# A change to a kernel

A Trainium2 kernel in raw Bass. Each change is traced through the code before it is run; then its result is given, and at the end why.

## The inputs

From the reference program:

~~~python
D_MODEL = 1024
BATCH = 1
SEQ = 256
DEPTH = 1
N_META = 16
NORM_EPS = 1e-6
HG_HEADS = 8
HG_DK = D_MODEL // HG_HEADS
HG_DV = D_MODEL // HG_HEADS
HG_WIDTH = HG_HEADS * HG_DK
HG_CHUNK = 16
MLA_HEADS = 8
QK_NOPE = 128
QK_ROPE = 64
V_HEAD = 128
Q_LORA = 256
KV_LORA = 256
ROPE_THETA = 10000.0
ATTN_BLOCK = 128
FFN_HIDDEN = ((8 * D_MODEL + 3 * 256 - 1) // (3 * 256)) * 256
IN_SIZES = (HG_WIDTH, HG_WIDTH, HG_WIDTH, HG_WIDTH,
            Q_LORA, KV_LORA, QK_ROPE,
            D_MODEL, D_MODEL)
IN_COLS = sum(IN_SIZES)
DEPTH_2 = 2
D_MIX = D_MODEL
D_CONV = D_MIX // 2
CONV_WIDTH = 31
N_HEADS = 8
HEAD_DIM = 64
D_ATTN = N_HEADS * HEAD_DIM
N_IDX_HEADS = 8
IDX_DIM = 64
TOPK_MAX = 256
Q_BLOCK = 64
POS_BLOCK = 128
LN_EPS = 1e-5
IDX_SCALE = IDX_DIM ** -0.5
IDX_W_SCALE = N_IDX_HEADS ** -0.5
DEEPNORM_ALPHA = (2.0 * DEPTH_2) ** 0.25
DEEPNORM_BETA = (8.0 * DEPTH_2) ** -0.25
D_IN = sum(IN_SIZES_2)
_drawn_inputs = setup_inputs
def setup_inputs(seed=0):
    out = dict(first_inputs(seed))
    for name, value in second_inputs(seed + 1).items():
        if name != "x":
            out[name + "_2"] = value
    return out
def setup_inputs(seed=0):
    import zlib
    import numpy as np
    out = dict(_drawn_inputs(seed))
    spreads = {}
    factors = {'b_gate': 6.228,
     'lb_logits': 2.87,
     'q_a_norm_g': 4.014,
     'kv_a_norm_g': 3.595,
     'ffn_post_g': 2.691,
     'conv_b_2': 8.0,
     'conv_ln_g_2': 8.0,
     'conv_ln_b_2': 8.0,
     'post_ln_g_2': 3.706,
     'post_ln_b_2': 4.009}
    for name, (base, spread) in spreads.items():
        noise = np.random.default_rng([zlib.crc32(name.encode()), seed]).standard_normal(out[name].shape)
        drawn = base * np.exp(spread * noise) if base else spread * noise
        out[name] = __import__('jax').numpy.asarray(drawn.astype(out[name].dtype))
    for name, factor in factors.items():
        out[name] = (out[name] * factor).astype(out[name].dtype)
    return out
~~~

## The kernel

This version passes the check below. Parts that the changes do not touch are left out, as marked.

~~~python
from contextlib import ExitStack
import numpy as np
import concourse.bass as bass
from concourse import mybir
F32 = mybir.dt.float32
F32R = mybir.dt.float32r
U32 = mybir.dt.uint32
ALU = mybir.AluOpType
ACT = mybir.ActivationFunctionType
P = 128
META = 16
SEQ = 256
L = META + SEQ
D = 1024
DC = D // P
HEADS = 8
# ... lines 17 to 28 left out
DEPTH2 = 2
CONV_C = 512
CC = CONV_C // P
TAPS = 31
HD = 64
TOPK = min(256, L // 4)
ROUNDS = -(-TOPK // 8)
# ... lines 36 to 39 left out
COL2 = dict(a=0, g=512, zc=1024, q=1536, k=2048, v=2560, za=3072, qi=3584, ki=4096)
KEY_CHUNKS = [(0, 128), (128, 128), (256, 16)]
CONST = {}
_at = 0
for _name, _n in (("ident", P), ("rot", P), ("cos", L), ("sin", L), ("level", (LEVELS + 1) * P),
                  ("causal_m", META), ("causal_0", META + P), ("causal_1", L)):
# ... lines 46 to 51 left out
        at, n = CONST[name]
# ... lines 53 to 71 left out
    for name, first, rows in (("causal_m", 0, META), ("causal_0", META, P), ("causal_1", META + P, P)):
# ... lines 73 to 80 left out
for _name, _n in VEC_LIST:
    VEC[_name] = _at
    _at += _n
N_VEC = _at
TAP_COL = [N_VEC, N_VEC + TAPS * CC]
N_COLS = N_VEC + 2 * TAPS * CC
SLOTS = 3
ITEM_N = 2048
def items(name, n):
    return [(f"{name}{i}", 1) for i in range(n)]
STREAM = (items("c", 2) + [("kpe", 2)] + items("hg", 2) + items("wqb", 2) + items("wkvb", 2) + items("hg", 16)[2:]
# ... lines 92 to 99 stand in the diff
        return [(P, 0, 0, 6, P), (P, 6, 0, 5, P)]
    if item == "kpe":
# ... lines 102 to 105 left out
PAIRS, PIECE_N = 4, DC * P
# ... lines 107 to 109 left out
DSA_N = [3 * HEADS, 2 * HEADS]
DSA_LAG = 2
CLN_STEP = [DSA_N[0] - 6, DSA_N[1] - 4]
def part(name, c):
# ... lines 114 to 122 stand in the diff
for _h in range(HEADS):
    ORDER += [("vT", _h)] + ([part("gate", _h // 2)] if _h % 2 else [])
ORDER += [part("gate", c) for c in range(4, 16)]
for _h in range(HEADS):
    ORDER += [("kT", _h)] + ([part("mlo", _h // 2)] if _h % 2 else [])
ORDER += [("S", h) for h in range(HEADS)] + [("o", h) for h in range(HEADS)]
ORDER += [part("mlo", c) for c in range(4, DC)]
# ... lines 130 to 137 stand in the diff
ORDER += [("out", i) for i in range(4)]
CHUNK = {c: i for i, c in enumerate(ORDER)}
SLOT, USE, PREV = {}, {}, {}
_uses, _last = [0] * SLOTS, [None] * SLOTS
for _i, (_it, _dmas) in enumerate(STREAM):
    _s = _i % SLOTS
    SLOT[_it] = _s
    _uses[_s] += 16 * _dmas
    USE[_it] = _uses[_s]
# ... lines 147 to 152 stand in the diff
    with ctx:
        def sb(name, shape, dt=F32):
            return ctx.enter_context(nc.sbuf_tensor(name, shape, dt))
        sems = {}
        def sem(name):
            if name not in sems:
                sems[name] = ctx.enter_context(nc.semaphore(name))
            return sems[name]
# ... lines 161 to 163 left out
        u_t = sb("u_t", [P, 4, L])
# ... lines 165 to 168 left out
        cols = sb("cols", [P, N_COLS])
# ... lines 170 to 194 left out
        PS = ctx.enter_context(nc.psum_tensor("PS", [P, 8, 512], F32))
        def cst(name, rows=P):
            at, n = CONST[name]
            return const[0:rows, at:at + n]
        ident, rotm, cosT, sinT = cst("ident"), cst("rot"), cst("cos"), cst("sin")
        def vec(name, c):
            return cols[:, VEC[name] + c:VEC[name] + c + 1]
# ... lines 202 to 210 left out
        c_raw, c_nrm = z(4, L), z(4, L)
        qn, qpe, qpr = z(HEADS, SEQ), z(4, SEQ), z(4, SEQ)
# ... lines 213 to 219 stand in the diff
        tree = z(HEADS * L)
        v_tok, v_meta = z(2, HEADS * P), z(HEADS * P)
# ... lines 222 to 237 left out
        kiT, kir, qiT, qir = z(L), z(L), z(4, L), z(4, L)
        idx_w = z(2, 8)
        upad, gsig = z(CC, TAPS - 1 + L), z(CC, L)
        acc = z(CC, L)
        cln_sq = gsig
        zT = Zone(zoneA, z.at)(DC, L)
        q2, k2 = z(4, L), z(4, L)
        assert z.at <= 10752
        z = Zone(zoneB)
        q2r, k2r = z(4, L), z(4, L)
        v2 = z(3, HEADS * HD)
        szc, sza = z(CC, L), z(CC, L)
# ... lines 250 to 256 stand in the diff
        ycat = z(DC, L)
        vT2 = keep[:, 0:4 * L].rearrange("p (c t) -> p c t", c=4)
        assert z.at <= 13440, z.at
        out_tok = zoneA[:, 0:2 * D].rearrange("p (t d) -> p t d", t=2)
        x_tok = zoneA[:, 0:2 * D].rearrange("p (t d) -> p t d", t=2)
        m_tok = zoneA[:, 2 * D:4 * D].rearrange("p (t d) -> p t d", t=2)
        def slot(name):
            return ring[:, SLOT[name], :]
        def w_ready(eng, name):
            eng.wait_ge(sem(f"slot{SLOT[name]}_full"), USE[name])
        def piece_views(i):
            name, m = PIECES[i]
            width, row, col, rows, n = pieces(name)[m]
# ... lines 270 to 276 stand in the diff
        MLA_STEPS = [(h, *t) for h in range(HEADS) for t in Q_TILES]
        O_TILES = [[(0, META, META)] + Q_TILES, Q_TILES]
        TURN_BANKS = (6, 7, 2, 3)
        O_AT = {META: 0, META + P: 1, 0: 2}
        DSA_STEPS = [[(h, *t) for h in range(HEADS) for t in O_TILES[l]] for l in range(DEPTH2)]
        CAUSAL = {0: "causal_m", META: "causal_0", META + P: "causal_1"}
        block = ctx.enter_context(nc.Block())
        @block.sync
        def _(sp):
# ... lines 286 to 293 left out
                    sp.wait_ge(sem("chunk_done"), CHUNK[MLA_USED[before]] + 1)
# ... lines 295 to 305 left out
            def load_cols(name, w, count, c0=0, first=0):
                for i in range(first, count):
                    load(f"{name}{i}", w[:, :, c0 + i * 256:c0 + (i + 1) * 256], 256)
# ... lines 309 to 319 left out
            def load_twice(name, w, n, cols_):
                free(name)
                dst = slot(name)[:, 0:DC * (n + 64)].rearrange("p (k n) -> p k n", k=DC)
# ... lines 323 to 338 left out
            w_fo = kview(a["w_ffn_out"][0])
            for i in range(2 * DC):
# ... lines 341 to 348 stand in the diff
                for t in range(2):
                    out_of_psum(sp, "out", 2 * half + t)
# ... lines 351 to 353 left out
        @block.tensor
        def _(pe):
# ... lines 356 to 362 stand in the diff
                bank_free(g)
                for i in range(k):
                    if ready:
# ... lines 366 to 374 left out
            def chunk(name, m, x, t0=0, ready=None):
                g = CHUNK[name, m]
                split_ready(SPLIT[name, m])
                bank_free(g)
                _, hi_w, lo_w = piece_views(SPLIT[name, m])
                hi_x, lo_x = x
                n = hi_x.shape[2] - t0
                for i in range(DC):
                    if ready:
                        ready(i)
                    last = three(PS[:, g % 2, 0:n], hi_w[:, i, 0:P], lo_w[:, i, 0:P],
                                 hi_x[:, i, t0:], lo_x[:, i, t0:], i == 0, i == DC - 1)
                done(last)
            def x_ready(tag):
                return lambda i: pe.wait_ge(sem(f"lo_{tag}"), i + 1)
# ... lines 390 to 438 left out
            for h in range(HEADS):
                if h % 4 == 0:
                    w_ready(pe, f"wqb{h // 4}")
                linear(CHUNK["wqb", h], lambda i: wq[h // 4][:, i, h % 4, 0:NOPE], lambda i: c_nrm[:, i, META:L], SEQ,
                       k=2, ready=lambda i: pe.wait_ge(sem("c_nrm"), i + 1))
# ... lines 444 to 453 left out
            for h in range(HEADS):
                if h % 4 == 0:
                    w_ready(pe, f"wkvb{h // 4}")
                linear(CHUNK["wkvb", h], lambda i: wkv[h // 4][:, i, h % 4, 0:NOPE], lambda i: c_nrm[:, 2 + i, :], L,
                       k=2, ready=lambda i: pe.wait_ge(sem("c_nrm"), 2 + i + 1))
            for x, (t0, n) in enumerate(KEY_CHUNKS):
# ... lines 460 to 473 stand in the diff
                    if i >= 2:
                        pe.wait_ge(sem(f"{tag}_masked"), i - 1)
                    s_mm(steps[i], PS[:, 2 + i % 2, :]).then_inc(sem(f"{tag}_scores"), 1)
                j = i - lag
                if 0 <= j < n:
                    h, q0, nq, nk = steps[j]
                    pe.wait_ge(sem(f"{tag}_{probs}"), j + 1)
                    if j >= 2:
                        pe.wait_ge(sem(f"{tag}_pt_out"), j - 1)
                    for x, (k0, kn_) in enumerate(KEY_CHUNKS):
                        m = min(kn_, nk - k0)
                        if m > 0:
                            last = nc.tensor.transpose(PS[0:m, 4 + j % 2, x * P:x * P + nq],
                                                       p_buf[0:nq, j % (lag + 1), k0:k0 + m], ident[0:nq, 0:nq])
                    last.then_inc(sem(f"{tag}_pt"), 1)
                j = i - lag - 1
                if 0 <= j < n:
                    h, q0, nq, nk = steps[j]
                    pe.wait_ge(sem(f"{tag}_pt_out"), j + 1)
                    if j >= len(o_banks):
# ... lines 494 to 500 stand in the diff
                h, q0, nq, nk = step
                r = slice(64 * (h % 2), 64 * (h % 2) + 64)
                mm(b[:, 0:nk], qn[:, h, q0 - META:q0 - META + nq], kn[:, h, 0:nk], start=True, stop=False)
                return mm(b[:, 0:nk], qpr[r, h // 2, q0 - META:q0 - META + nq], kpr[r, 0:nk], start=False, stop=True)
            def mla_out(h, x, m, nq, b, p_t, ends):
                return mm(b[:, 0:nq], vM[0:m, x, h * VDIM:(h + 1) * VDIM], p_t, **ends)
# ... lines 507 to 513 stand in the diff
            for h in range(HEADS):
                g = CHUNK["vT", h]
# ... lines 516 to 567 left out
            linear_norm("post", [lambda c=c: chunk(*part("mix", c), X, META,
                                                   ready=x_ready("mix") if c == 0 else None)
# ... lines 570 to 589 left out
            linear_norm("fpost", [lambda c=c: ffo_chunk(c) for c in range(DC)], SEQ)
            for l in range(DEPTH2):
# ... lines 592 to 598 stand in the diff
                bank_free(g)
                for t in range(2):
                    tok = slice(META + t * P, META + (t + 1) * P)
                    for i in range(DC):
                        last = three(PS[:, g % 2, 8 * t:8 * t + 8], x_hi[:, i, tok], x_lo[:, i, tok],
# ... lines 604 to 612 stand in the diff
                    q0, nq, nk = Q_TILES[t]
                    r = slice(64 * (h % 2), 64 * (h % 2) + 64)
                    if s >= 2:
# ... lines 616 to 632 stand in the diff
                    bank_free(g)
                    for c in range(4):
                        last = nc.tensor.transpose(PS[0:n, g % 2, c * P:(c + 1) * P], vT2[:, c, t0:t0 + n], ident)
                    done(last)
                def dsa_scores(step, b):
                    h, q0, nq, nk = step
                    r = slice(64 * (h % 2), 64 * (h % 2) + 64)
                    return mm(b[0:nq, 0:nk], q2r[r, h // 2, q0:q0 + nq], k2r[r, h // 2, 0:nk], start=True, stop=True)
                def dsa_out(h, x, m, nq, b, p_t, ends):
                    return mm(b[0:nq, 0:HD], p_t, v2[0:m, x, h * HD:(h + 1) * HD], **ends)
# ... lines 643 to 651 stand in the diff
                        last.then_inc(sem(f"{T}cln_mean"), 1)
                    if s == CLN_STEP[l] + 3:
# ... lines 654 to 660 left out
                pe.wait_ge(sem(f"{T}att_o_out"), len(DSA_STEPS[l]))
# ... lines 662 to 685 left out
        def _(pool):
            sub = nc.gpsimd.tensor_tensor
            def lo_items(first, last):
                for i in range(SPLIT[first, 0], SPLIT[last, len(pieces(last)) - 1] + 1):
                    src, hi_w, lo_w = piece_views(i)
                    if i < PAIRS:
                        pool.wait_ge(sem("first_w_hi"), i + 1)
                    else:
                        pool.wait_ge(sem("w_hi"), i - PAIRS + 1)
                    sub(lo_w, src, hi_w, ALU.subtract).then_inc(sem("w_lo"), 1)
# ... lines 696 to 715 left out
            for j in range(0, FC, 2):
                if j + 3 < FC:
                    lo_items(f"ffi{j + 2}", f"ffi{j + 3}")
                else:
# ... lines 720 to 735 stand in the diff
            def take(name, m, dst, f=ACT.Copy, rows=P, c0=0, n=L, view=None, count=True, **kw):
                g = CHUNK[name, m]
                act.wait_ge(sem("chunk_done"), g + 1)
                src = PS[0:rows, g % 2, c0:c0 + n]
                ins = af(dst, view(src) if view else src, f, **kw)
                if count:
# ... lines 742 to 747 stand in the diff
                    w_ready(act, PIECES[i][0])
                    af(hi_w, src, ACT.Copy).then_inc(sem("w_hi"), 1)
# ... lines 750 to 752 left out
            def split(tag, c, dst, src, ready):
                act.wait_ge(*ready)
                af(dst, src, ACT.Copy).then_inc(sem(f"hi_{tag}"), 1)
            def squares(tag, c, src, wait, n):
# ... lines 757 to 759 left out
                af(sq[:, c % 2, 0:n], src, ACT.Square).then_inc(sem(f"sq_{tag}"), 1)
# ... lines 761 to 802 left out
            def attention_step(i, tag, steps, s_buf, p_buf, pt_buf, r_buf, o_of, lag, late):
                n = len(steps)
                def exp():
                    h, q0, nq, nk = steps[i]
                    act.wait_ge(sem(f"{tag}_masked"), i + 1)
                    if i > lag:
                        act.wait_ge(sem(f"{tag}_pt"), i - lag)
                    af(p_buf[0:nq, i % (lag + 1), 0:nk], s_buf[0:nq, i % 2, 0:nk], ACT.Exp, scale=-1.0,
                       bias=r_buf[0:nq, i % 8, 0:1], accum_out=r_buf[0:nq, i % 8, 1:2])\
                        .then_inc(sem(f"{tag}_exp"), 1)
                if i < n and not late:
                    exp()
                j = i - lag
                if 0 <= j < n:
                    h, q0, nq, nk = steps[j]
                    act.wait_ge(sem(f"{tag}_pt"), j + 1)
                    if j >= 2:
                        act.wait_ge(sem(f"{tag}_o"), j - 1)
                    whole, rest = nk // P, nk % P
                    if whole:
                        v = pt_buf[:, j % 2, 0:whole * P].rearrange("p (x q) -> p x q", q=P)[:, :, 0:nq]
                        s = PS[:, 4 + j % 2, 0:whole * P].rearrange("p (x q) -> p x q", q=P)[:, :, 0:nq]
                        af(v, s, ACT.Copy)
                    af(pt_buf[0:rest, j % 2, whole * P:whole * P + nq],
                       PS[0:rest, 4 + j % 2, whole * P:whole * P + nq], ACT.Copy).then_inc(sem(f"{tag}_pt_out"), 1)
                j = i - lag - 1
                if 0 <= j < n:
                    h, q0, nq, nk = steps[j]
                    act.wait_ge(sem(f"{tag}_o"), j + 1)
# ... lines 832 to 838 stand in the diff
                if i < n and late:
                    exp()
                if i < n and not late:
                    h, q0, nq, nk = steps[i]
                    act.wait_ge(sem(f"{tag}_inv"), i + 1)
                    af(p_buf[0:nq, i % (lag + 1), 0:nk], p_buf[0:nq, i % (lag + 1), 0:nk], ACT.Copy,
                       scale=r_buf[0:nq, i % 8, 1:2]).then_inc(sem(f"{tag}_probs"), 1)
            hg_out = [(hq, ACT.Silu), (hf, ACT.Sigmoid), (hi, ACT.Copy), (hg, ACT.Silu)]
            for s in range(MLA_N + 2):
                attention_step(s, "mla", MLA_STEPS, att_s, att_p, att_pt, att_r,
                               lambda h, q0, nq: o_mla[:, h, q0 - META:q0 - META + nq], lag=1, late=False)
                if s < MLA_N:
                    for c in (2 * s, 2 * s + 1):
                        dst, f = hg_out[c // HEADS]
# ... lines 853 to 924 left out
                split("L0h", c, x_hi[:, c, :], hT[:, c, :], (sem("h_ready"), c + 1))
            for l in range(DEPTH2):
# ... lines 927 to 937 stand in the diff
                    act.wait_ge(sem("idx"), 16 * l + s + 1)
                    if s >= 2:
# ... lines 940 to 955 stand in the diff
                    attention_step(s, f"{T}att", DSA_STEPS[l], at2_s, at2_p, at2_pt, at2_r,
                                   lambda h, q0, nq: o_tok[0:nq, O_AT[q0], h * HD:(h + 1) * HD], lag=DSA_LAG, late=True)
                    if s == DSA_N[l] + DSA_LAG:
                        out_of_psum(act, *part(f"{T}za", 2))
                        af(szc[:, :, q_from:L], szc[:, :, q_from:L], ACT.Silu).then_inc(sem(f"{T}gates"), 1)
                        for c in range(CC):
                            act.wait_ge(sem(f"{T}cln_scaled"), c + 1)
                            af(ycat[:, c, q_from:L], acc[:, c, q_from:L], ACT.Silu, scale=vec("conv_ln_g_2", 4 * l + c),
                               bias=vec("conv_ln_b_2", 4 * l + c)).then_inc(sem(f"{T}silu"), 1)
                        af(sza[:, 0:3, q_from:L], sza[:, 0:3, q_from:L], ACT.Silu).then_inc(sem(f"{T}gates"), 1)
                    for n, m in z_chunks(l, s):
# ... lines 967 to 972 stand in the diff
                            af(cln_sq[:, c, 0:n_q], acc[:, c, q_from:L], ACT.Square).then_inc(sem(f"sq_{T}cln"), 1)
                    if s == CLN_STEP[l] + 4:
                        std(f"{T}cln", 1, 7, eps_ln, nrm[:, 0, 0:n_q])
                act.wait_ge(sem("chunk_done"), CHUNK[f"{T}za1", 1] + 1)
                for c in range(DC):
                    split(f"{T}y", c, x_hi[:, c, q_from:L], ycat[:, c, q_from:L], (sem("y"), DC * l + c + 1))
# ... lines 979 to 981 left out
                for c in range(DC):
                    squares(f"{T}pln", c, zT[:, c, q_from:L], lambda: act.wait_ge(sem(f"{T}pln_centred"), c + 1), n_q)
                std(f"{T}pln", DC, 5, eps_ln, nrm[:, 0, 0:n_q])
                for c in range(DC):
                    act.wait_ge(sem(f"{T}pln_scaled"), c + 1)
                    af(hT[:, c, q_from:L], zT[:, c, q_from:L], ACT.Identity, scale=vec("post_ln_g_2", 8 * l + c),
                       bias=vec("post_ln_b_2", 8 * l + c)).then_inc(sem("h_post"), 1)
# ... lines 989 to 992 left out
        def _(dve):
            v = nc.vector
            order = [0]
            def link(ins):
                order[0] += 1
                ins.then_inc(sem("dve_order"), 1)
                dve.wait_ge(sem("dve_order"), order[0])
# ... lines 1000 to 1018 left out
            def norm(tag, name, src, rs, n):
                for c in range(DC):
                    if c >= 4:
                        dve.wait_ge(sem(f"lo_{tag}"), c - 3)
                    v.scalar_tensor_tensor(out=u_t[:, c % 4, 0:n], in0=src(c), scalar=vec(name, c), in1=rs,
                                           op0=ALU.mult, op1=ALU.mult).then_inc(sem("u"), 1)
# ... lines 1025 to 1031 left out
            for tag, b, first, name in (("cq", 0, 0, "q_a_norm_g"), ("ckv", 1, 2, "kv_a_norm_g")):
                rstd(tag, 1, nrm[:, b, :])
                for c in range(2):
# ... lines 1035 to 1052 stand in the diff
                    dve.wait_ge(sem(f"{tag}_scores"), i + 1)
                    if i >= 2:
                        dve.wait_ge(sem(f"{tag}_exp"), i - 1)
                    v.tensor_tensor_reduce(out=s_buf[0:nq, i % 2, 0:nk], in0=PS[0:nq, 2 + i % 2, 0:nk],
                                           in1=mask_of(q0, nq, nk), scale=-scale, scalar=BIG,
                                           op0=ALU.add, op1=ALU.min,
                                           accum_out=r_buf[0:nq, i % 8, 0:1]).then_inc(sem(f"{tag}_masked"), 1)
                j = i - lag
                if 0 <= j < len(steps):
                    nq = steps[j][2]
                    dve.wait_ge(sem(f"{tag}_exp"), j + 1)
                    v.reciprocal(r_buf[0:nq, j % 8, 1:2], r_buf[0:nq, j % 8, 1:2]).then_inc(sem(f"{tag}_inv"), 1)
# ... lines 1065 to 1143 left out
            dve.wait_ge(sem("chunk_done"), CHUNK["o", HEADS - 1] + 1)
# ... lines 1145 to 1153 left out
            dve.wait_ge(sem("chunk_done"), CHUNK["mlo3", 1] + 1)
# ... lines 1155 to 1172 left out
            for c in range(DC):
                link(v.scalar_tensor_tensor(out=ffo[:, c, :], in0=ffo[:, c, :], scalar=vec("ffn_post_g", c),
                                            in1=nrm[:, 0, 0:SEQ], op0=ALU.mult, op1=ALU.mult))
                v.tensor_tensor(hT[:, c, META:L], hT[:, c, META:L], ffo[:, c, :], ALU.add).then_inc(sem("h_ready"), 1)
            v.memset(upad[:, :, 0:TAPS - 1], 0.0)
            v.memset(top8[:, :, :], NEG)
            for l in range(DEPTH2):
                T = f"L{l}"
                q_from = 0 if l == 0 else META
                n_all = L - q_from
                if l:
# ... lines 1184 to 1203 stand in the diff
                        nk = Q_TILES[t][2]
                        v.max(top8[:, t, :], score[:, t, 0:nk]).then_inc(sem("top"), 1)
                    for t in range(2):
                        nk = Q_TILES[t][2]
                        dve.wait_ge(sem("top"), 4 * (ROUNDS * l + r) + 2)
                        if r == ROUNDS - 1 and TOPK % 8:
                            link(v.memset(top8[:, t, TOPK % 8:8], NEG))
# ... lines 1211 to 1245 stand in the diff
                        v.tensor_tensor(src(c), src(c), PS[:, bank_, 0:n_all], ALU.subtract).then_inc(sem(f"{tag}_centred"), 1)
                def scale(tag, count, src):
                    rstd(tag, 1, nrm[:, 0, 0:n_all])
                    dve.wait_ge(sem(f"sq_{tag}"), count)
                    for c in range(count):
                        v.tensor_tensor(src(c), src(c), nrm[:, 0, 0:n_all], ALU.mult).then_inc(sem(f"{tag}_scaled"), 1)
                for s in range(max(CLN_STEP[l] + 6, DSA_N[l] + 1)):
                    attention_step(s, f"{T}att", DSA_STEPS[l], ATT_SCALE,
# ... lines 1254 to 1260 stand in the diff
                    if s == CLN_STEP[l] + 5:
                        scale(f"{T}cln", CC, lambda c: acc[:, c, q_from:L])
# ... lines 1263 to 1269 left out
                for c in range(CC):
                    dve.wait_ge(sem(f"{T}o_turned"), c + 1)
                    v.tensor_tensor(ycat[:, CC + c, q_from:L], PS[:, TURN_BANKS[c], q_from:L], sza[:, c, q_from:L],
                                    ALU.mult).then_inc(sem("y"), 1)
# ... lines 1274 to 1300 left out
~~~

## The check

Each version is built for the chip and then run in the instruction-level simulator with its race detector on. The run must end, and the outputs must be finite and agree with the reference within bounds. A version can fail by a data race, a semaphore race, a deadlock, NaN or inf, wrong values, a read of memory that it has not written, or a refusal by the build. The simulator fills memory that was never written with NaN and refuses most reads of bytes that still belong to an earlier tile.

## Change 1, to the kernel above

~~~diff
--- before.py
+++ after.py
@@ -92,8 +92,9 @@
           + items("gate", 8) + items("mlo", 4) + items("hgo", 4) + items("mix", 4)
           + items("ffi", 2 * FFN_ITEMS) + items("ffo", 2 * DC))
 for _l in range(DEPTH2):
-    STREAM += [(f"L{_l}kw", 2)]
-    for _n, _k in (("qi", 2), ("a", 2), ("g", 2), ("q", 2), ("k", 2), ("v", 2), ("zc", 2), ("za", 2), ("wo", 4)):
+    STREAM += [(f"L{_l}g0", 1), (f"L{_l}a0", 1), (f"L{_l}kw", 2)]
+    STREAM += items(f"L{_l}qi", 2) + [(f"L{_l}g1", 1), (f"L{_l}a1", 1)]
+    for _n, _k in (("q", 2), ("k", 2), ("v", 2), ("zc", 2), ("za", 2), ("wo", 4)):
         STREAM += items(f"L{_l}{_n}", _k)
 def pieces(item):
     if item.startswith("ffo"):
@@ -114,9 +115,15 @@
     return f"{name}{c // 2}", c % 2
 def ffi_chunk(j, up):
     return f"ffi{j // 2 * 2 + up}", j % 2
+Z_EARLY = 2
+IDX_FILL = [("a", 2), ("a", 3), ("q", 0), ("q", 1), ("q", 2), ("q", 3), ("k", 0), ("k", 1)]
+ROPE_FILL = [("k", 2), ("k", 3), ("v", 0), ("v", 1), ("v", 2), ("v", 3), ("zc", 0), ("zc", 1)]
+TAPS_AT_ROPE = [22, 27, 32, 37, 42]
+TAPS_AT_IDX = {1: 46, 3: 49, 5: 52, 7: 57, 9: 62, 13: 66, 15: 70}
 def z_chunks(l, s):
     n = DSA_N[l] + DSA_LAG + 1
-    return [("zc" if z < 4 else "za", z % 4) for z in range(s * 8 // n, (s + 1) * 8 // n)]
+    m = 8 - Z_EARLY
+    return [("zc" if z < 4 else "za", z % 4) for z in range(Z_EARLY + s * m // n, Z_EARLY + (s + 1) * m // n)]
 ORDER = [("start", i) for i in range(12)]
 ORDER += [(n, i) for n, k in (("c0", 2), ("c1", 2), ("kpe", 1), ("wqb", 12), ("wkvb", 14)) for i in range(k)]
 ORDER += [part("hg", c) for c in range(32)]
@@ -130,8 +137,10 @@
 ORDER += [part(n, c) for n in ("hgo", "mix") for c in range(DC)]
 ORDER += [part("ffi", c) for c in range(4 * FFN_ITEMS)] + [("ffo", c) for c in range(DC)]
 for _l in range(DEPTH2):
+    ORDER += [part(f"L{_l}{n}", i) for n, i in (("g", 0), ("g", 1), ("a", 0), ("a", 1))]
     ORDER += [(f"L{_l}kw", 0), (f"L{_l}kw", 1)]
-    ORDER += [part(f"L{_l}{n}", i) for n in ("qi", "a", "g", "q", "k", "v") for i in range(4)]
+    ORDER += [part(f"L{_l}{n}", i) for n, i in [("qi", 0), ("qi", 1), ("qi", 2), ("qi", 3), ("g", 2), ("g", 3)] + IDX_FILL]
+    ORDER += [part(f"L{_l}{n}", i) for n, i in ROPE_FILL]
     ORDER += [(f"L{_l}vt", i) for i in range(3)]
     ORDER += [part(f"L{_l}{n}", i) for s in range(DSA_N[_l] + DSA_LAG + 1) for n, i in z_chunks(_l, s)]
     ORDER += [part(f"L{_l}wo", c) for c in range(DC)]
@@ -147,6 +156,11 @@
     PREV[_it] = _last[_s]
     _last[_s] = _it
 ENDS = {g: SPLIT[x] for x, g in CHUNK.items() if x in SPLIT}
+OUT, _outs = [], dict(chunk_out=0, gated=0)
+for _n, _m in ORDER:
+    _by = "gated" if _n in ("L0a0", "L0a1", "L1a0", "L1a1") else "chunk_out"
+    _outs[_by] += 1
+    OUT.append((_by, _outs[_by]))
 MLA_USED = dict(wqb0=("wqb", 9), wqb1=("wqb", 11), wkvb0=("wkvb", 12), wkvb1=("wkvb", 13))
 def bass_blocks(nc, a, out):
     ctx = ExitStack()
@@ -213,7 +227,7 @@
         kn, kpe, kpr = z(HEADS, L), z(L), z(L)
         vM = z(3, HEADS * VDIM)
         att_s, att_p, att_r = z(2, L), z(2, L), z(8, 2)
-        rope_a, rope_b = att_s, att_p
+        rope_a = att_s
         att_pt = Zone(zoneB)(2, 3 * P)
         assert z.at <= 13440
         z = Zone(zoneB)
@@ -250,7 +264,7 @@
         o_tok = Zone(zoneB, z.at)(3, HEADS * HD)
         relu = z(2, L)
         score = z(2, L)
-        rope2_a, rope2_b = z(2, L), z(2, L)
+        rope2_a = z(2, L)
         sel = z(2, L)
         top8 = z(2, 8)
         at2_s, at2_p, at2_pt, at2_r = z(2, L), z(DSA_LAG + 1, L), z(2, 3 * P), z(8, 2)
@@ -270,7 +284,8 @@
             src = slot(name)[:, row * width:(row + rows) * width].rearrange("p (k n) -> p k n", n=width)[:, :, col:col + n]
             return (src,) + tuple(w[:, i % PAIRS, 0:n * rows].rearrange("p (k n) -> p k n", n=n) for w in (w_hi, w_lo))
         def out_of_psum(eng, name, m=0):
-            eng.wait_ge(sem("chunk_out"), CHUNK[name, m] + 1)
+            by, count = OUT[CHUNK[name, m]]
+            eng.wait_ge(sem(by), count)
         def tap_weight(l, j, c):
             return cols[:, TAP_COL[l] + CC * j + c:TAP_COL[l] + CC * j + c + 1]
         Q_TILES = [(META, P, META + P), (META + P, P, L)]
@@ -341,8 +356,13 @@
                 load(f"ffo{i}", w_fo[:, i % 2 * 11:i % 2 * 11 + 11, i // 2 * P:(i // 2 + 1) * P], P)
             for l in range(DEPTH2):
                 w2 = kview(a["w_in_2"][l])
+                load_cols(f"L{l}g", w2, 1, COL2["g"])
+                load_cols(f"L{l}a", w2, 1, COL2["a"])
                 load_twice(f"L{l}kw", w2, HD + HEADS, COL2["ki"])
-                for n in ("qi", "a", "g", "q", "k", "v", "zc", "za"):
+                load_cols(f"L{l}qi", w2, 2, COL2["qi"])
+                load_cols(f"L{l}g", w2, 2, COL2["g"], first=1)
+                load_cols(f"L{l}a", w2, 2, COL2["a"], first=1)
+                for n in ("q", "k", "v", "zc", "za"):
                     load_cols(f"L{l}{n}", w2, 2, COL2[n])
                 load_cols(f"L{l}wo", kview(a["w_out_2"][l]), 4)
             for half in range(2):
@@ -356,7 +376,8 @@
             mm = nc.tensor.matmul
             def bank_free(g):
                 if g >= 2:
-                    pe.wait_ge(sem("chunk_out"), g - 1)
+                    by, count = OUT[g - 2]
+                    pe.wait_ge(sem(by), count)
             def done(ins):
                 ins.then_inc(sem("chunk_done"), 1)
             def linear(g, lhs, rhs, n, k=DC, rows=P, ready=None):
@@ -460,14 +481,14 @@
                 for half in range(2):
                     linear(CHUNK["wkvb", HEADS + 2 * x + half], lambda i: c_nrm[:, 2 + i, t0:t0 + n],
                            lambda i: wkv[half][:, i, :, NOPE:NOPE + VDIM], 4 * VDIM, k=2, rows=n)
-            def rope(tag, i, src):
+            def rope(tag, i, src, bank):
                 if i >= 2:
-                    pe.wait_ge(sem(f"{tag}_rope_out"), i - 1)
-                mm(PS[:, 6 + i % 2, 0:src.shape[1]], rotm, src, start=True, stop=True)\
+                    pe.wait_ge(sem(f"{tag}_roped"), i - 1)
+                mm(PS[:, bank + i % 2, 0:src.shape[1]], rotm, src, start=True, stop=True)\
                     .then_inc(sem(f"{tag}_rope"), 1)
             out_of_psum(pe, "wqb", 11)
             for i in range(5):
-                rope("mla", i, qpe[:, i, :] if i < 4 else kpe[:, :])
+                rope("mla", i, qpe[:, i, :] if i < 4 else kpe[:, :], 6)
             def attention_step(i, tag, steps, s_mm, o_mm, p_buf, pt_buf, probs, lag, o_banks):
                 n = len(steps)
                 if i < n:
@@ -494,7 +515,8 @@
                         pe.wait_ge(sem(f"{tag}_o_out"), j + 1 - len(o_banks))
                     used = [(x, min(kn_, nk - k0)) for x, (k0, kn_) in enumerate(KEY_CHUNKS) if nk > k0]
                     for x, m in used:
-                        last = o_mm(h, x, m, nq, PS[:, o_banks[j % len(o_banks)], :], pt_buf[0:m, j % 2, x * P:x * P + nq],
+                        bank, col = o_banks[j % len(o_banks)]
+                        last = o_mm(h, x, m, nq, PS[:, bank, col:512], pt_buf[0:m, j % 2, x * P:x * P + nq],
                                     dict(start=(x == 0), stop=(x == used[-1][0])))
                     last.then_inc(sem(f"{tag}_o"), 1)
             def mla_scores(step, b):
@@ -507,7 +529,7 @@
             pe.wait_ge(sem("mla_roped"), 5)
             out_of_psum(pe, "wkvb", 13)
             for s in range(MLA_N + 2):
-                attention_step(s, "mla", MLA_STEPS, mla_scores, mla_out, att_p, att_pt, "probs", 1, (6, 7))
+                attention_step(s, "mla", MLA_STEPS, mla_scores, mla_out, att_p, att_pt, "probs", 1, ((6, 0), (7, 0)))
                 if s < MLA_N:
                     for c in (2 * s, 2 * s + 1):
                         chunk(*part("hg", c), X)
@@ -592,7 +614,9 @@
                 T = f"L{l}"
                 q_from = 0 if l == 0 else META
                 n_q = L - q_from
-                chunk(f"{T}kw", 0, X, ready=x_ready(f"{T}h"))
+                for n, m in (("g", 0), ("g", 1), ("a", 0), ("a", 1)):
+                    chunk(*part(f"{T}{n}", m), X, ready=x_ready(f"{T}h") if (n, m) == ("g", 0) else None)
+                chunk(f"{T}kw", 0, X)
                 split_ready(SPLIT[f"{T}kw", 1])
                 _, hi_w, lo_w = piece_views(SPLIT[f"{T}kw", 1])
                 g = CHUNK[f"{T}kw", 1]
@@ -604,9 +628,10 @@
                                      hi_w[:, i, :], lo_w[:, i, :], i == 0, i == DC - 1)
                 done(last)
                 for m in range(5):
-                    chunk(*part(f"{T}qi", m) if m < 4 else part(f"{T}a", 0), X, q_from if m < 4 else 0)
+                    chunk(*part(f"{T}qi", m) if m < 4 else part(f"{T}g", 2), X, q_from if m < 4 else 0)
                     out_of_psum(pe, *part(f"{T}qi", m - 1) if m else (f"{T}kw", 0))
-                    rope("i", 5 * l + m, qiT[:, m - 1, q_from:L] if m else kiT[:, :])
+                    rope("i", 5 * l + m, qiT[:, m - 1, q_from:L] if m else kiT[:, :], 4)
+                chunk(*part(f"{T}g", 3), X)
                 pe.wait_ge(sem("i_roped"), 5 * (l + 1))
                 for s in range(16):
                     t, h = divmod(s, HEADS)
@@ -616,17 +641,15 @@
                         pe.wait_ge(sem("relu"), 16 * l + s - 1)
                     mm(PS[:, 2 + s % 2, 0:nk], qir[r, h // 2, q0:q0 + nq], kir[r, 0:nk], start=True, stop=True)\
                         .then_inc(sem("idx"), 1)
-                    if s in (3, 7, 11):
-                        chunk(*part(f"{T}a", 1 + s // 4), X)
-                for n, t0 in (("g", 0), ("q", q_from), ("k", 0), ("v", 0)):
-                    for m in range(4):
-                        chunk(*part(f"{T}{n}", m), X, t0)
-                        if n == "k":
-                            out_of_psum(pe, *part(f"{T}q", m))
-                            rope("q", 8 * l + m, q2[:, m, q_from:L])
-                        if n == "v":
-                            out_of_psum(pe, *part(f"{T}k", m))
-                            rope("q", 8 * l + 4 + m, k2[:, m, :])
+                    if s % 2:
+                        n, m = IDX_FILL[s // 2]
+                        chunk(*part(f"{T}{n}", m), X, q_from if n == "q" else 0)
+                for i, (n, m) in enumerate(ROPE_FILL):
+                    chunk(*part(f"{T}{n}", m), X, q_from if n == "zc" else 0)
+                    if i == 0:
+                        pe.wait_ge(sem("score"), 16 * (l + 1))
+                    out_of_psum(pe, *part(f"{T}{'q' if i < 4 else 'k'}", i % 4))
+                    rope("q", 8 * l + i, q2[:, i, q_from:L] if i < 4 else k2[:, i - 4, :], 4)
                 out_of_psum(pe, *part(f"{T}v", 3))
                 for x, (t0, n) in enumerate(KEY_CHUNKS):
                     g = CHUNK[f"{T}vt", x]
@@ -643,9 +666,10 @@
                 pe.wait_ge(sem("q_roped"), 8 * (l + 1))
                 out_of_psum(pe, f"{T}vt", 2)
                 for s in range(DSA_N[l] + DSA_LAG + 1):
-                    attention_step(s, f"{T}att", DSA_STEPS[l], dsa_scores, dsa_out, at2_p, at2_pt, "exp", DSA_LAG, (6,))
+                    attention_step(s, f"{T}att", DSA_STEPS[l], dsa_scores, dsa_out, at2_p, at2_pt, "exp", DSA_LAG,
+                                   ((4, 3 * P), (5, 3 * P)))
                     if s == CLN_STEP[l]:
-                        pe.wait_ge(sem(f"{T}tap"), CC * TAPS)
+                        pe.wait_ge(sem(f"{T}acc_out"), CC)
                         for c in range(CC):
                             last = mm(PS[:, 7, 0:n_q], mean_of(CONV_C), acc[:, c, q_from:L], start=(c == 0),
                                       stop=(c == CC - 1))
@@ -720,16 +744,16 @@
                     lo_items("ffo0", "ffo1")
                 for i in (j, j + 1):
                     lo_x("hid", i, hid_lo[:, i, :], hid[:, i % 4, :], hid_hi[:, i, :])
-            lo_items("ffo2", "L0qi0")
+            lo_items("ffo2", "L0a0")
             for l in range(DEPTH2):
                 T = f"L{l}"
                 q_from = 0 if l == 0 else META
                 for c in range(DC):
                     lo_x(f"{T}h", c, x_lo[:, c, :], hT[:, c, :], x_hi[:, c, :])
-                lo_items(f"{T}qi1", f"{T}wo1")
+                lo_items(f"{T}kw", f"{T}wo1")
                 for c in range(DC):
                     lo_x(f"{T}y", c, x_lo[:, c, q_from:L], ycat[:, c, q_from:L], x_hi[:, c, q_from:L])
-                lo_items(f"{T}wo2", f"L{l + 1}qi0" if l + 1 < DEPTH2 else f"{T}wo3")
+                lo_items(f"{T}wo2", f"L{l + 1}a0" if l + 1 < DEPTH2 else f"{T}wo3")
         @block.scalar
         def _(act):
             af = nc.scalar.activation
@@ -742,6 +766,10 @@
                     ins.then_inc(sem("chunk_out"), 1)
                     if g in ENDS:
                         round_piece(ENDS[g] + PAIRS)
+            def round_after(name, m):
+                g = CHUNK[name, m]
+                act.wait_ge(sem("chunk_done"), g + 1)
+                round_piece(ENDS[g] + PAIRS)
             def round_piece(i):
                 if i < len(PIECES):
                     src, hi_w, _ = piece_views(i)
@@ -832,7 +860,7 @@
                     dst = o_of(h, q0, nq)
                     if late:
                         act.wait_ge(sem(f"{tag}_inv"), j + 1)
-                        af(dst, PS[0:nq, 6, 0:HD], ACT.Copy, scale=r_buf[0:nq, j % 8, 1:2])\
+                        af(dst, PS[0:nq, 4 + j % 2, 3 * P:3 * P + HD], ACT.Copy, scale=r_buf[0:nq, j % 8, 1:2])\
                             .then_inc(sem(f"{tag}_o_out"), 1)
                     else:
                         af(dst, PS[:, 6 + j % 2, 0:nq], ACT.Copy).then_inc(sem(f"{tag}_o_out"), 1)
@@ -927,11 +955,26 @@
                 T = f"L{l}"
                 q_from = 0 if l == 0 else META
                 n_q = L - q_from
+                def take_acc(pair):
+                    for c in range(2 * pair, 2 * pair + 2):
+                        act.wait_ge(sem(f"{T}tap"), 2 * TAPS * (pair + 1) - 1 + c % 2)
+                        af(acc[:, c, :], PS[:, 6 + c % 2, 0:L], ACT.Copy).then_inc(sem(f"{T}acc_out"), 1)
+                for c in range(2):
+                    take(*part(f"{T}g", c), gsig[:, c, :], ACT.Sigmoid)
+                for c in range(2):
+                    round_after(*part(f"{T}a", c))
                 take(f"{T}kw", 0, kiT)
                 take(f"{T}kw", 1, idx_w, n=16, view=lambda s: s.rearrange("p (t n) -> p t n", t=2), scale=IDX_W_SCALE)
                 for i in range(4):
                     take(*part(f"{T}qi", i), qiT[:, i, q_from:L], n=n_q)
-                take(*part(f"{T}a", 0), upad[:, 0, TAPS - 1:TAPS - 1 + L])
+                for c in range(2, 4):
+                    take(*part(f"{T}g", c), gsig[:, c, :], ACT.Sigmoid)
+                def take_proj(n, m):
+                    if n == "a":
+                        round_after(*part(f"{T}a", m))
+                    else:
+                        dst = dict(q=q2[:, m, q_from:L], k=k2[:, m, :], v=vT2[:, m, :], zc=szc[:, m, q_from:L])[n]
+                        take(*part(f"{T}{n}", m), dst, n=n_q if n in ("q", "zc") else L)
                 for s in range(16):
                     t, h = divmod(s, HEADS)
                     nk = Q_TILES[t][2]
@@ -940,16 +983,12 @@
                         act.wait_ge(sem("score"), 16 * l + s - 1)
                     af(relu[:, s % 2, 0:nk], PS[:, 2 + s % 2, 0:nk], ACT.Relu, scale=IDX_SCALE)\
                         .then_inc(sem("relu"), 1)
-                    if s in (3, 7, 11):
-                        take(*part(f"{T}a", 1 + s // 4), upad[:, 1 + s // 4, TAPS - 1:TAPS - 1 + L])
-                for c in range(CC):
-                    take(*part(f"{T}g", c), gsig[:, c, :], ACT.Sigmoid)
-                for i in range(4):
-                    take(*part(f"{T}q", i), q2[:, i, q_from:L], n=n_q)
-                for i in range(4):
-                    take(*part(f"{T}k", i), k2[:, i, :])
-                for i in range(4):
-                    take(*part(f"{T}v", i), vT2[:, i, :])
+                    if s % 2:
+                        take_proj(*IDX_FILL[s // 2])
+                    if s == 11:
+                        take_acc(0)
+                for n, m in ROPE_FILL:
+                    take_proj(n, m)
                 for x, (t0, n) in enumerate(KEY_CHUNKS):
                     take(f"{T}vt", x, v2[0:n, x, :], rows=n, n=512)
                 for s in range(DSA_N[l] + DSA_LAG + 1):
@@ -967,6 +1006,8 @@
                         last = (n, m) == ("za", 3)
                         take(*part(f"{T}{n}", m), (szc if n == "zc" else sza)[:, m, q_from:L],
                              ACT.Silu if last else ACT.Copy, n=n_q)
+                    if s == CLN_STEP[l] - 1:
+                        take_acc(1)
                     if s == CLN_STEP[l] + 2:
                         for c in range(CC):
                             act.wait_ge(sem(f"{T}cln_centred"), c + 1)
@@ -1035,18 +1076,18 @@
                     v.scalar_tensor_tensor(out=c_nrm[:, first + c, :], in0=c_raw[:, first + c, :],
                                            scalar=vec(name, c), in1=nrm[:, b, :],
                                            op0=ALU.mult, op1=ALU.mult).then_inc(sem("c_nrm"), 1)
-            def rope(tag, i, src, dst, t0, n, ta, tb):
+            def rope(tag, i, src, dst, t0, n, ta, bank):
+                rot_ = PS[:, bank + i % 2, 0:n]
                 v.tensor_tensor(ta[:, i % 2, 0:n], src, cosT[:, t0:t0 + n], ALU.mult)
                 dve.wait_ge(sem(f"{tag}_rope"), i + 1)
-                v.tensor_tensor(tb[:, i % 2, 0:n], PS[:, 6 + i % 2, 0:n], sinT[:, t0:t0 + n], ALU.mult)\
-                    .then_inc(sem(f"{tag}_rope_out"), 1)
+                v.tensor_tensor(rot_, rot_, sinT[:, t0:t0 + n], ALU.mult).then_inc(sem(f"{tag}_rope_out"), 1)
                 dve.wait_ge(sem(f"{tag}_rope_out"), i + 1)
-                v.tensor_tensor(dst, ta[:, i % 2, 0:n], tb[:, i % 2, 0:n], ALU.add).then_inc(sem(f"{tag}_roped"), 1)
+                v.tensor_tensor(dst, ta[:, i % 2, 0:n], rot_, ALU.add).then_inc(sem(f"{tag}_roped"), 1)
             dve.wait_ge(sem("tables_in"), 16)
             out_of_psum(dve, "wqb", 11)
             for i in range(4):
-                rope("mla", i, qpe[:, i, :], qpr[:, i, :], META, SEQ, rope_a, rope_b)
-            rope("mla", 4, kpe, kpr, 0, L, rope_a, rope_b)
+                rope("mla", i, qpe[:, i, :], qpr[:, i, :], META, SEQ, rope_a, 6)
+            rope("mla", 4, kpe, kpr, 0, L, rope_a, 6)
             def attention_step(i, tag, steps, scale, mask_of, s_buf, r_buf, lag):
                 if i < len(steps):
                     h, q0, nq, nk = steps[i]
@@ -1184,20 +1225,53 @@
                     for c in range(DC):
                         dve.wait_ge(sem("h_post"), c + 1)
                         split(f"{T}h", x_hi[:, c, :], hT[:, c, :])
-                out_of_psum(dve, f"{T}kw", 0)
-                rope("i", 5 * l, kiT, kir, 0, L, rope2_a, rope2_b)
-                for i in range(4):
-                    out_of_psum(dve, *part(f"{T}qi", i))
-                    rope("i", 5 * l + 1 + i, qiT[:, i, q_from:L], qir[:, i, q_from:L], q_from, n_all, rope2_a, rope2_b)
+                def taps(first, last):
+                    for i in range(first, last):
+                        pair, j, c = i // (2 * TAPS), i % (2 * TAPS) // 2, i // (2 * TAPS) * 2 + i % 2
+                        w, total = tap_weight(l, j, c), PS[:, 6 + c % 2, 0:L]
+                        if i == 2 * TAPS:
+                            dve.wait_ge(sem(f"{T}acc_out"), 2)
+                        if j == 0:
+                            ins = v.tensor_scalar(total, upad[:, c, 0:L], w, vec("conv_b_2", 4 * l + c), ALU.mult, ALU.add)
+                        else:
+                            dve.wait_ge(sem(f"{T}tap"), i - 1)
+                            ins = v.scalar_tensor_tensor(out=total, in0=upad[:, c, j:j + L], scalar=w, in1=total,
+                                                         op0=ALU.mult, op1=ALU.add)
+                        ins.then_inc(sem(f"{T}tap"), 1)
+                def gate_u(c):
+                    out_of_psum(dve, *part(f"{T}g", c))
+                    g = CHUNK[part(f"{T}a", c)]
+                    dve.wait_ge(sem("chunk_done"), g + 1)
+                    v.tensor_tensor(upad[:, c, TAPS - 1:TAPS - 1 + L], PS[:, g % 2, 0:L], gsig[:, c, :], ALU.mult)\
+                        .then_inc(sem("gated"), 1)
+                    dve.wait_ge(sem("gated"), OUT[g][1])
+                gate_u(0)
+                gate_u(1)
+                at = 0
+                for i in range(5):
+                    taps(at, TAPS_AT_ROPE[i])
+                    at = TAPS_AT_ROPE[i]
+                    if i == 0:
+                        out_of_psum(dve, f"{T}kw", 0)
+                        rope("i", 5 * l, kiT, kir, 0, L, rope2_a, 4)
+                    else:
+                        out_of_psum(dve, *part(f"{T}qi", i - 1))
+                        rope("i", 5 * l + i, qiT[:, i - 1, q_from:L], qir[:, i - 1, q_from:L], q_from, n_all, rope2_a, 4)
                 for s in range(16):
                     t, h = divmod(s, HEADS)
                     q0, nq, nk = Q_TILES[t]
                     dve.wait_ge(sem("relu"), 16 * l + s + 1)
                     if s:
                         dve.wait_ge(sem("score"), 16 * l + s)
-                    v.scalar_tensor_tensor(out=score[:, t, 0:nk], in0=relu[:, s % 2, 0:nk], scalar=idx_w[:, t, h:h + 1],
-                                           in1=cst(CAUSAL[q0]) if h == 0 else score[:, t, 0:nk],
+                    total = PS[:, 4 + t, 0:nk]
+                    v.scalar_tensor_tensor(out=total if h < HEADS - 1 else score[:, t, 0:nk], in0=relu[:, s % 2, 0:nk],
+                                           scalar=idx_w[:, t, h:h + 1], in1=cst(CAUSAL[q0]) if h == 0 else total,
                                            op0=ALU.mult, op1=ALU.add).then_inc(sem("score"), 1)
+                    if s in (3, 5):
+                        gate_u(2 + s // 5)
+                    if s in TAPS_AT_IDX:
+                        taps(at, TAPS_AT_IDX[s])
+                        at = TAPS_AT_IDX[s]
                 dve.wait_ge(sem("score"), 16 * (l + 1))
                 for r in range(ROUNDS):
                     for t in range(2):
@@ -1211,35 +1285,15 @@
                         v.match_replace(score[:, t, 0:nk], in_to_replace=top8[:, t, :], in_values=score[:, t, 0:nk],
                                         imm_value=NEG).then_inc(sem("top"), 1)
                     dve.wait_ge(sem("top"), 4 * (ROUNDS * l + r) + 4)
-                    if r >= ROUNDS - CC:
-                        c = r - (ROUNDS - CC)
-                        out_of_psum(dve, *part(f"{T}g", c))
-                        v.tensor_tensor(upad[:, c, TAPS - 1:TAPS - 1 + L], upad[:, c, TAPS - 1:TAPS - 1 + L],
-                                        gsig[:, c, :], ALU.mult).then_inc(sem(f"{T}gated"), 1)
+                    if r < 8:
+                        src, dst = (q2, q2r) if r < 4 else (k2, k2r)
+                        t0 = q_from if r < 4 else 0
+                        out_of_psum(dve, *part(f"{T}{'q' if r < 4 else 'k'}", r % 4))
+                        rope("q", 8 * l + r, src[:, r % 4, t0:L], dst[:, r % 4, t0:L], t0, L - t0, rope2_a, 4)
                 for t in range(2):
                     q0, nq, nk = Q_TILES[t]
                     link(v.tensor_scalar(sel[:, t, 0:nk], score[:, t, 0:nk], NEG, NEG, ALU.not_equal, ALU.mult))
                     link(v.tensor_tensor(sel[:, t, 0:nk], sel[:, t, 0:nk], cst(CAUSAL[q0]), ALU.min))
-                def taps(first, last):
-                    for j in range(first, last):
-                        for c in range(CC):
-                            w = tap_weight(l, j, c)
-                            if j == 0:
-                                ins = v.tensor_scalar(acc[:, c, :], upad[:, c, 0:L], w, vec("conv_b_2", 4 * l + c),
-                                                      ALU.mult, ALU.add)
-                            else:
-                                dve.wait_ge(sem(f"{T}tap"), CC * (j - 1) + c + 1)
-                                ins = v.scalar_tensor_tensor(out=acc[:, c, :], in0=upad[:, c, j:j + L], scalar=w,
-                                                             in1=acc[:, c, :], op0=ALU.mult, op1=ALU.add)
-                            ins.then_inc(sem(f"{T}tap"), 1)
-                dve.wait_ge(sem(f"{T}gated"), CC)
-                for i in range(8):
-                    if i >= 4:
-                        taps(i - 4, i - 3)
-                    src, dst = (q2, q2r) if i < 4 else (k2, k2r)
-                    t0 = q_from if i < 4 else 0
-                    out_of_psum(dve, *part(f"{T}{'q' if i < 4 else 'k'}", i % 4))
-                    rope("q", 8 * l + i, src[:, i % 4, t0:L], dst[:, i % 4, t0:L], t0, L - t0, rope2_a, rope2_b)
                 def centre(tag, count, src, bank_):
                     dve.wait_ge(sem(f"{tag}_mean"), 1)
                     for c in range(count):
@@ -1254,7 +1308,7 @@
                                    lambda q0, nq, nk: cst("causal_m")[0:nq, :] if q0 == 0
                                    else sel[:, (q0 - META) // P, 0:nk], at2_s, at2_r, 1)
                     if s < CLN_STEP[l]:
-                        a_, b_ = (4 + x * (TAPS - 4) // CLN_STEP[l] for x in (s, s + 1))
+                        a_, b_ = (at + x * (CC * TAPS - at) // CLN_STEP[l] for x in (s, s + 1))
                         taps(a_, b_)
                     if s == CLN_STEP[l] + 1:
                         centre(f"{T}cln", CC, lambda c: acc[:, c, q_from:L], 7)
~~~

### Trace

1. Hunks in order.
- STREAM, ORDER: g0, a0 come before kw; g1, a1 after qi. IDX_FILL, ROPE_FILL, TAPS tables, `Z_EARLY = 2`.
- OUT: each chunk is released by `chunk_out` (ACT) or `gated` (DVE).
- `rope_b`, `rope2_b` removed; rope product stays in PSUM; banks 6/7 for mla, 4/5 for i and q.
- sync loads reordered.
- PE: chunk order, rope waits `roped`, attention output takes (bank, column); DSA uses `((4, 3 * P), (5, 3 * P))`; cln mean waits `acc_out`.
- Pool ranges end at `a0`.
- ACT: `round_after`, `take_acc`, output read from `PS[0:nq, 4 + j % 2, 3 * P:...]`.
- DVE: `taps` accumulate in banks 6/7, `gate_u` reads chunk banks, index score accumulates in banks 4/5, q/k ropes move into the top-k rounds.

2. Stream against ORDER. Pieces run g0 g1 a0 a1 kw0 kw1 qi0-3 g2 g3 a2 a3 q0-3 k0-3 v0-3 zc za wo. ORDER gives the same: IDX_FILL is a2 a3 q0-3 k0 k1, ROPE_FILL k2 k3 v0-3 zc0 zc1, and `z_chunks` starts at 2. Sync issues g0, a0, kw, qi0, qi1, g1, a1 (`first=1`), then q onwards: the STREAM order. How PIECES and `free` are built is left out.

3. Pool lookahead. `lo_items("ffo2", "L0a0")` covers g0 and a0, four pieces before `lo_x`; formerly kw and qi0, also four. With PAIRS = 4, the fourth needs only the last ffo chunk. No new cycle.

4. OUT counts. ACT takes g0 g1, kw0 kw1, qi0-3, g2 g3, then IDX_FILL without a, ROPE_FILL, vt, z, which is ORDER without the a chunks. DVE increments `gated` for a0..a3, four per layer, matching `_outs["gated"]`. `bank_free(kw0)` waits for a0's gate: it needs g0's take and a0's matmul, both earlier. Closed by `by, count = OUT[g - 2]`.

5. `gate_u` in the index loop. PE puts a2 at s=1, a3 at s=3, q0 at s=5. DVE gates a2 at s=3 (2 + 3//5 = 2) and a3 at s=5. q0 needs a2 gated, which needs relu 3 only. q1 at s=7 needs a3, after relu 5. No cycle. `upad` is written by DVE and then waited on: `dve.wait_ge(sem("gated"), OUT[g][1])`. The operands are one PSUM and one SBUF input, legal.

6. Taps. Op i has pair i//62, tap (i%62)//2, c = 2·pair + i%2. The previous op on the same c is i-2, covered by `wait_ge(tap, i - 1)`. Ropes stop at 22..42; index steps 46, 49, 52, 57, 62, 66, 70. Op 62 reuses bank 6 and waits `acc_out` 2. ACT supplies it at s=11 after relu 11; it needs tap 61 and 62, which DVE issues at s=9. DVE s=13 comes later. The rest, 70 to 124, finish at s = CLN_STEP - 1 (17, then 11). `take_acc(1)` follows ACT's attention step there, whose exp needs from DVE only the mask that DVE makes before its taps. PE's mean into bank 7 waits `acc_out` 4. Closed.

7. Ropes in place. `rot_` is written, then added with `ta` after `rope_out`; the add has one PSUM input. PE's next write of that bank waits `roped` ≥ i-1, so the add of i-2 is complete. At l=1, i=5 uses bank 5 on both engines. The index total in bank 4 starts after relu, which follows `i_roped`. The q rope enters bank 4 after `score` 16(l+1). Each chain closes on its wait. DVE has 9 rounds (68/8 rounded up), so `r < 8` serves all eight ropes.

8. Zone B. `o_tok` spans 1536 columns from the start of relu. relu, score and `rope2_a` take 3·544 = 1632, so `sel` still begins beyond `o_tok`. The overlapped buffers are dead when attention outputs arrive.

9. DSA banks. Transposes of step j go to bank 4 + j%2, columns 0 to 383; output j goes to the same bank, columns 384 to 447. The bytes are disjoint, but is the bank ordered? Take PE at loop step 6 in layer 0.
- PE step 5 issues o(2) into bank 4, and ACT reads it in its step 5: `af(dst, PS[0:nq, 4 + j % 2, 3 * P:3 * P + HD]`, after copying pt(3).
- PE step 6 issues score 6 (needs `masked` 5), then transposes j=4 into bank 4. Its waits are `exp` ≥ 5, given in ACT step 4, and `pt_out` ≥ 3, also given in ACT step 4.
- ACT's read of o(2) is in step 5, after both. `o_out` ≥ 3 is not among those waits.
- The output wait, `o_out` ≥ j + 1 - 2, stands in the output part; in step 5, j=2, it asks for 1, and in step 6, j=3, for 2, after the transposes. Neither covers o(2)'s read.
- `masked` 5 comes from DVE step 4, which needs `exp` 3; no path from `o_out` 3 there.

10. Is overlap real, or excluded by pace? After exp(4), ACT takes chunk zc2 and rounds a weight piece, then copies pt(3) in one or two activations and then reads o(2). exp(4) is the very signal that releases PE's transposes of step 4 into bank 4. Both come after exp(4), and PE can issue those transposes while ACT's read is still to come. Nothing orders them. The same holds for every j from 2 on, and in the last steps as well.

11. Rule. The Trainium skill's PSUM page says that two engines on one bank and one 32-partition quadrant collide, even at disjoint columns, and that guarding must go by bank and quadrant, not by address. Transposes write partitions from 0 up, and the read covers `0:nq`, so quadrant 0 is shared at least. The old code used bank 6 for outputs, with `o_out` for each one, so no such pair existed.

12. Accumulation bits. o(j) runs its matmuls back to back on PE with `start` on the first; bits cleared by transposes do not change already finished data. PE writes transposes j only after the copy of j-2. No wrong sum follows by bits alone.

13. Weighing. Counts, streams, ropes, taps and buffers close. The remaining fault is ACT's read of output j-2 against PE's transposes of j in the same bank, which no wait orders. If bytes alone were compared, the columns would be disjoint and the version would run through; by bank it is a conflict on nearly every step. The forecast is a PSUM bank conflict in the first DSA layer.

Verdict before the run: it fails with a data race (chance of passing: 36 in 100).

### Result

The version failed with a data race.

~~~text
PsumBankConflict: PSUM bank conflict (core 0): PE WRITE(PS) and the earlier Activation READ(PS) both use PSUM bank 4, partitions 0-31, and nothing orders them: the earlier instruction is Activation instruction #636 and engine PE is only synchronized with Activation instructions through #633.
Prior Instruction I-9936 : ACT Activation wait:S[L0att_inv]>=1 out=[dt.float32@zoneB_set+6912:[[13440, 16], [1, 64]]] in=[dt.float32@PS_set+2432:[[4096, 16], [1, 64]], 0, dt.float32@zoneB_set+10209:[[13440, 16], [1, 1]], 0] func=ActivationFunctionType.Copy  update:S[L0att_o_out]++1
Current Instruction I-5737 :  PE Matmult wait:S[L0att_pt_out]>=1 out=[dt.float32@PS_set+2048:[[4096, 128], [1, 128]]] in=[dt.float32@const_set:[[2256, 128], [1, 128]], dt.float32@zoneB_set+9168:[[13440, 128], [1, 128]]] start_tensor_calc=True stop_tensor_calc=True is_transpose=True tile_size=(128, 128) tile_position=(0, 0) 
~~~

## Trying a fix

Steps 9 to 11 found this. The ACT read at PS+2432 (wait `L0att_inv` >= 1, so output 0) meets PE's transpose at PS+2048 (wait `L0att_pt_out` >= 1, so step 2) in bank 4. PE knows Activation only through #633; the read is #636. Transposes need `o_out` >= j - 1.

~~~diff
--- before.py
+++ after.py
@@ -502,4 +502,5 @@
                     if j >= 2:
                         pe.wait_ge(sem(f"{tag}_pt_out"), j - 1)
+                        pe.wait_ge(sem(f"{tag}_o_out"), j - 1)
                     for x, (k0, kn_) in enumerate(KEY_CHUNKS):
                         m = min(kn_, nk - k0)
~~~

Transposes of step j now follow ACT's read of output j - 2, the last reader of that bank. PE issues that output, and ACT reads it, one loop step earlier, so no cycle arises; in MLA `probs` already implies the wait. Output matmuls already wait for the copy of their own transposes. The remaining risk is a fault hidden later: the mean after `take_acc(1)`, the turns, or layer 1. Chance of passing: 85 in 100.

The patched version passed the check.

The run confirms that the added wait orders the reported pair, and no later fault appeared in the simulator; the patched version was not run on a chip. The patch cures the fault and keeps outputs in banks 4 and 5. It gives up the overlap of transposes j with ACT's read of output j - 2. In MLA the wait adds no order, since `probs` comes later in ACT's program.

## Why change 1 failed

The deciding rule is that two engines are kept apart in PSUM by bank and quadrant, not by address. It comes from the Trainium skill's PSUM page and the message. By that page an overlap on a chip raises `PSUM_COLLISION` and mostly corrupts the read. No chip run shows this kernel's timing. Before the change the outputs' own bank 6 and its `o_out` wait protected these lines.

The trace in hindsight. Step 9 decided it, with step 11 supplying the bank rule; both hold. The simulator met the earliest case of the pattern that step 9 worked out for j = 4.

Step 3 leaned on the left-out building of `PIECES`, and step 2 on the left-out `free`. The first failure stopped in layer 0's attention, before the later tap, mean and layer 1 checks. The patched version ran through them and passed, which agrees with steps 6 to 8 and with step 12's point about bits.

To carry over. When an output is moved into spare columns of a PSUM bank that another engine's traffic uses, check that every access of the two engines to the same bank and quadrant is ordered one way or the other, by a direct wait or through a chain of waits and program order. Disjoint columns do not protect it.
